# A change to a kernel

A Trainium2 kernel in Tile. Each change is traced through the code before it is run; then its result is given, and at the end why.

## The inputs

From the reference program:

~~~python
D_MODEL = 1024
BATCH = 1
SEQ = 256
DEPTH = 2
HEAD_DIM = 64
N_HEADS = D_MODEL // HEAD_DIM
HEADS_A = (N_HEADS * 3) // 8
HEADS_B = N_HEADS // 4
HEADS_C = N_HEADS - HEADS_A - HEADS_B
D_A = HEADS_A * HEAD_DIM
D_B = HEADS_B * HEAD_DIM
D_C = HEADS_C * HEAD_DIM
D_MIX = D_A + D_B + D_C
D_PROJ = 2 * D_A + 2 * D_B + 3 * D_C
CONV_A_WIDTH = 31
CONV_C_WIDTH = 3
CHUNK = 128
D_FF = 128 * ((8 * D_MODEL // 3 + 127) // 128)
RMS_EPS = 1e-6
LN_EPS = 1e-5
SPLITS = [int(s) for s in np.cumsum([D_A, D_A, D_B, D_B, D_C, D_C, D_C])[:-1]]
kernel_name = "hybrid_conformer_gmlp_shortconv_macaron"
_first_inputs = setup_inputs
_narrow_inputs = setup_inputs
~~~

The reference program's inputs, by name, type and shape:

~~~text
x: float32 [1, 256, 1024]
ffn1_norm: float32 [2, 1024]
ffn1_w_gate: float32 [2, 1024, 2816]
ffn1_w_up: float32 [2, 1024, 2816]
ffn1_w_down: float32 [2, 2816, 1024]
mix_norm: float32 [2, 1024]
w_in: float32 [2, 1024, 2432]
conv_a_w: float32 [2, 31, 384]
conv_a_b: float32 [2, 384]
ln_a_g: float32 [2, 384]
ln_a_b: float32 [2, 384]
ln_v_g: float32 [2, 256]
ln_v_b: float32 [2, 256]
w_s: float32 [2, 4, 128, 128]
b_s: float32 [2, 4, 128]
conv_c_w: float32 [2, 3, 384]
w_out: float32 [2, 1024, 1024]
ffn2_norm: float32 [2, 1024]
ffn2_w_gate: float32 [2, 1024, 2816]
ffn2_w_up: float32 [2, 1024, 2816]
ffn2_w_down: float32 [2, 2816, 1024]
final_norm: float32 [1024]
~~~

## The kernel

This version passes the check below.

~~~python
from contextlib import ExitStack
import concourse.bass as bass
import concourse.tile as tile
from concourse import mybir
from concourse.masks import make_identity
from concourse._compat import with_exitstack
F32 = mybir.dt.float32
F32R = mybir.dt.float32r
I32 = mybir.dt.int32
AF = mybir.ActivationFunctionType
ALU = mybir.AluOpType
PSUM = bass.MemoryType.PSUM
P = 128
L = 2
D = 1024
T = 256
DT = D // P
FF = 2816
FT = FF // P
NA, NB, NC = 3, 2, 3
NIN = 2 * NA + 2 * NB + 3 * NC
HB = 4
CHUNK = 128
NCH = T // CHUNK
WA = 31
WC = 3
RMS_EPS = 1e-6
LN_EPS = 1e-5
RSQRT_SEED = float(0x5F3759DF)
COL = {}
_n = 0
for _name, _w in (
    ("ffn1_norm", DT), ("mix_norm", DT), ("ffn2_norm", DT),
    ("conv_a_w", NA * WA), ("conv_a_b", NA), ("ln_a_g", NA), ("ln_a_b", NA),
    ("ln_v_g", NB), ("ln_v_b", NB), ("conv_c_w", NC * WC),
):
    COL[_name] = _n
    _n += _w
LCOLS = _n
NCOLS = L * LCOLS + DT
A_VAL, A_GATE, B_U, B_V = 0, NA, 2 * NA, 2 * NA + NB
C_B = 2 * NA + 2 * NB
C_C, C_X = C_B + NC, C_B + 2 * NC
IN_ORDER = [t for i in range(NA) for t in (A_GATE + i, A_VAL + i)]
IN_ORDER += [B_V + i for i in range(NB)] + [B_U + i for i in range(NB)]
IN_ORDER += [t for i in range(NC) for t in (C_C + i, C_X + i, C_B + i)]
PAGE_BLOCKS = 8
PAGE = PAGE_BLOCKS * P
PER_LOAD = 2
AHEAD = 8
BACK = 6
@with_exitstack
def hybrid_trunk(ctx, tc, x_t, par, w_st, b_s, wts, out):
    nc = tc.nc
    const = ctx.enter_context(tc.tile_pool(name="const", bufs=1))
    raws = ctx.enter_context(tc.tile_pool(name="raws", bufs=3))
    parts = ctx.enter_context(tc.tile_pool(name="parts", bufs=10))
    acts = ctx.enter_context(tc.tile_pool(name="acts", bufs=1))
    work = ctx.enter_context(tc.tile_pool(name="work", bufs=44))
    tmp = ctx.enter_context(tc.tile_pool(name="tmp", bufs=2))
    ps_mm = ctx.enter_context(tc.tile_pool(name="ps_mm", bufs=6, space=PSUM))
    ps_sm = ctx.enter_context(tc.tile_pool(name="ps_sm", bufs=2, space=PSUM))
    pages = []
    state = {"next": 0, "at": 0}
    n_pages = wts.shape[0] * PER_LOAD
    def load_pages():
        n = state["next"] // PER_LOAD
        raw = raws.tile([P, PER_LOAD, PAGE], F32, tag="raw", name=f"raw{n}")
        src = wts[n].rearrange("p (a c) -> p a c", c=PAGE)
        if n < 2:
            for i in range(PER_LOAD):
                nc.sync.dma_start(raw[:, i, :], src[:, i, :])
        else:
            nc.sync.dma_start(raw, src)
        for i in range(PER_LOAD):
            hi = parts.tile([P, PAGE], F32R, tag="hi", name=f"hi{n}_{i}")
            lo = parts.tile([P, PAGE], F32R, tag="lo", name=f"lo{n}_{i}")
            nc.scalar.copy(hi, raw[:, i, :])
            nc.vector.tensor_sub(lo, raw[:, i, :], hi)
            pages.append((hi, lo))
        state["next"] += PER_LOAD
    def weights(n):
        at = state["at"]
        state["at"] += n
        last = (at + n - 1) // PAGE_BLOCKS
        while state["next"] < min(last + 1 + AHEAD, n_pages):
            load_pages()
        got = []
        for i in range(at, at + n):
            hi, lo = pages[i // PAGE_BLOCKS]
            c = i % PAGE_BLOCKS * P
            got.append((hi[:, c:c + P], lo[:, c:c + P]))
        return got
    def mm(ps, w, act, ks, first, last):
        for k in ks:
            (wh, wl), (xh, xl) = w[k], act[k]
            nc.tensor.matmul(ps, wh, xh, start=k == first, stop=False)
            nc.tensor.matmul(ps, wh, xl, start=False, stop=False)
            nc.tensor.matmul(ps, wl, xh, start=False, stop=k == last)
    x = [acts.tile([P, T], F32, tag=f"x{d}", name=f"x{d}") for d in range(DT)]
    xall = x_t.rearrange("p (d t) -> p d t", t=T)
    par_sb = const.tile([P, NCOLS], F32, name="par_sb")
    nc.scalar.dma_start(par_sb, par)
    for d in range(DT):
        nc.scalar.dma_start(x[d], xall[:, d, :])
    ident = const.tile([P, P], F32, name="ident")
    make_identity(nc, ident)
    ones = const.tile([P, 1], F32, name="ones")
    nc.vector.memset(ones, 1.0)
    ones_sq = const.tile([P, P], F32, name="ones_sq")
    nc.gpsimd.memset(ones_sq, 1.0)
    wst = const.tile([P, L, HB, CHUNK], F32, name="wst")
    bsb = const.tile([P, L, NB, CHUNK], F32, name="bsb")
    apad = [const.tile([P, WA - 1 + T], F32, name=f"apad{i}") for i in range(NA)]
    zpad = [const.tile([P, WC - 1 + T], F32, name=f"zpad{i}") for i in range(NC)]
    for t, n in [(t, WA - 1) for t in apad] + [(t, WC - 1) for t in zpad]:
        nc.gpsimd.memset(t[:, :n], 0.0)
    def load_gating():
        nc.scalar.dma_start(wst, w_st)
        nc.gpsimd.affine_select(
            out=wst, in_=wst, pattern=[[0, L * HB], [1, CHUNK]],
            compare_op=ALU.is_ge, fill=0.0, base=0, channel_multiplier=-1,
        )
        for l in range(L):
            for h in range(HB):
                nc.scalar.dma_start(
                    bsb[(h % 2) * 64:(h % 2) * 64 + 64, l, h // 2, :],
                    b_s[l, h:h + 1, :].broadcast_to([64, CHUNK]),
                )
    def col(l, name, i):
        c = (L * LCOLS if name == "final_norm" else l * LCOLS + COL[name]) + i
        return par_sb[:, c:c + 1]
    def rsqrt_rows(ps, scale, eps, name):
        m = tmp.tile([P, 2], F32, tag="rs_m", name=f"{name}_m")
        nc.vector.tensor_scalar(m, ps, scale, eps, ALU.mult, ALU.add)
        yi = tmp.tile([P, 2], I32, tag="rs_i", name=f"{name}_i")
        nc.vector.tensor_scalar(yi, m.bitcast(I32), -0.5, RSQRT_SEED, ALU.mult, ALU.add)
        y = yi.bitcast(F32)
        for it in range(3):
            a = tmp.tile([P, 2], F32, tag="rs_a", name=f"{name}_a{it}")
            b = tmp.tile([P, 2], F32, tag="rs_b", name=f"{name}_b{it}")
            y2 = tmp.tile([P, 2], F32, tag="rs_y", name=f"{name}_y{it}")
            nc.vector.scalar_tensor_tensor(a, y, -0.5, y, ALU.mult, ALU.mult)
            nc.vector.tensor_mul(b, a, m)
            nc.vector.scalar_tensor_tensor(y2, b, 1.5, y, ALU.add, ALU.mult)
            y = y2
        pb = ps_sm.tile([P, T], F32, tag="sm", name=f"{name}_pb")
        for h in range(2):
            nc.tensor.matmul(
                pb[:, h * P:(h + 1) * P], y[:, h:h + 1].broadcast_to([P, P]), ident,
                start=True, stop=True,
            )
        return pb
    def token_sums(tiles, name):
        ps = ps_sm.tile([P, 2], F32, tag="sm", name=f"{name}_ps")
        for h in range(2):
            for n, t in enumerate(tiles):
                nc.tensor.matmul(
                    ps[:, h:h + 1], t[:, h * P:(h + 1) * P], ones,
                    start=n == 0, stop=n == len(tiles) - 1,
                )
        return ps
    class Norm:
        def __init__(self, l, name):
            self.l, self.name, self.act = l, name, {}
            self.id = f"{name}{l}"
            self.sums = []
        def feed(self, d, split=True):
            if split:
                g = col(self.l, self.name, d)
                xh = acts.tile([P, T], F32R, tag=f"xh{d}", name=f"{self.id}_xh{d}")
                xl = acts.tile([P, T], F32R, tag=f"xl{d}", name=f"{self.id}_xl{d}")
                nc.scalar.activation(xh, x[d], AF.Copy, scale=g)
                nc.vector.scalar_tensor_tensor(xl, x[d], g, xh, ALU.mult, ALU.subtract)
                self.act[d] = (xh, xl)
            tag, bufs = ("sq0", 2) if d == 0 else ("sq", 3)
            sq = tmp.tile([P, T], F32, tag=tag, bufs=bufs, name=f"{self.id}_sq{d}")
            nc.scalar.activation(sq, x[d], AF.Square)
            if d == 0 or d >= DT - 2:
                self.sums.append(sq)
            else:
                nc.vector.tensor_add(self.sums[0], self.sums[0], sq)
        def finish(self, want):
            ps = token_sums(self.sums, self.id)
            pb = rsqrt_rows(ps, 1.0 / D, RMS_EPS, self.id)
            got = []
            for n, (func, scale) in enumerate(want):
                r = tmp.tile([P, T], F32, tag=f"rb{n}", name=f"{self.id}_rb{n}")
                nc.scalar.activation(r, pb, func, scale=scale)
                got.append(r)
            return got
    def split_act(src, name):
        hi = work.tile([P, T], F32R, tag="w", name=f"{name}_h")
        lo = work.tile([P, T], F32R, tag="w", name=f"{name}_l")
        nc.scalar.copy(hi, src)
        nc.vector.tensor_sub(lo, src, hi)
        return hi, lo
    def lead(groups, act, n):
        out_ps = []
        for w, name in groups:
            ps = ps_mm.tile([P, T], F32, tag="mm", name=name)
            mm(ps, w, act, range(n - 1), 0, n - 1)
            out_ps.append(ps)
        for (w, _), ps in zip(groups, out_ps):
            mm(ps, w, act, [n - 1], 0, n - 1)
        return out_ps
    def ffn(l, s, norm, nxt):
        act = norm.act
        rb = rbh = None
        mid = {}
        early = {}
        for f in range(FT):
            nm = f"f{l}{s}_{f}"
            if f == 0:
                gs = []
                for ff in range(2):
                    w = weights(2 * DT)
                    gs += [(w[:DT], f"f{l}{s}_{ff}_pg"), (w[DT:], f"f{l}{s}_{ff}_pu")]
                pss = lead(gs, act, DT)
                early = {0: pss[:2], 1: pss[2:]}
                rb, rbh = norm.finish([(AF.Copy, 1.0), (AF.Copy, 0.5)])
            if f in early:
                pg, pu = early[f]
            else:
                w = weights(2 * DT)
                pg = ps_mm.tile([P, T], F32, tag="mm", name=f"{nm}_pg")
                mm(pg, w[:DT], act, range(DT), 0, DT - 1)
                pu = ps_mm.tile([P, T], F32, tag="mm", name=f"{nm}_pu")
                mm(pu, w[DT:], act, range(DT), 0, DT - 1)
            g = tmp.tile([P, T], F32, tag="g", name=f"{nm}_g")
            nc.vector.tensor_mul(g, pg, rb)
            sg = tmp.tile([P, T], F32, tag="sg", name=f"{nm}_sg")
            nc.scalar.activation(sg, g, AF.Silu)
            m = tmp.tile([P, T], F32, tag="m", name=f"{nm}_m")
            nc.vector.tensor_mul(m, pu, sg)
            mid[f] = split_act(m, nm)
        for d in range(DT):
            w = weights(FT)
            pd = ps_mm.tile([P, T], F32, tag="mm", name=f"f{l}{s}_pd{d}")
            mm(pd, w, mid, range(FT), 0, FT - 1)
            t = tmp.tile([P, T], F32, tag="t", name=f"f{l}{s}_t{d}")
            nc.vector.tensor_mul(t, pd, rbh)
            nc.vector.tensor_add(x[d], t, x[d])
            nxt.feed(d, split=nxt.name != "final_norm")
    def layer_norm(tiles, eps, name):
        n = len(tiles)
        psm = ps_sm.tile([P, T], F32, tag="sm", name=f"{name}_mean")
        for i, t in enumerate(tiles):
            nc.tensor.matmul(psm, ones_sq, t, start=i == 0, stop=i == n - 1)
        xc, sq = [], []
        for i, t in enumerate(tiles):
            c = work.tile([P, T], F32, tag="w", name=f"{name}_c{i}")
            nc.vector.scalar_tensor_tensor(c, psm, -1.0 / (n * P), t, ALU.mult, ALU.add)
            q = work.tile([P, T], F32, tag="w", name=f"{name}_q{i}")
            nc.scalar.activation(q, c, AF.Square)
            xc.append(c)
            sq.append(q)
        ps = token_sums(sq, name)
        return xc, rsqrt_rows(ps, 1.0 / (n * P), eps, name)
    def conv_ops(l, i, ap, c0, c1):
        taps = COL["conv_a_w"] + l * LCOLS + i * WA
        wt = [par_sb[:, taps + j:taps + j + 1] for j in range(WA)]
        yield lambda: nc.vector.tensor_scalar(
            c0, ap[:, 0:T], wt[0], col(l, "conv_a_b", i), ALU.mult, ALU.add)
        yield lambda: nc.vector.tensor_scalar(c1, ap[:, 1:1 + T], wt[1], None, ALU.mult)
        for j in range(2, WA):
            c = (c0, c1)[j % 2]
            yield lambda j=j, c=c: nc.vector.scalar_tensor_tensor(
                c, ap[:, j:j + T], wt[j], c, ALU.mult, ALU.add)
        yield lambda: nc.vector.tensor_add(c0, c0, c1)
    def mixer(l, norm, nxt):
        act = norm.act
        nm = f"m{l}"
        psd = {}
        conv, back = [], []
        def drain(n):
            for _ in range(min(n, len(back))):
                back.pop(0)()
        def proj(j):
            if j in psd:
                return psd.pop(j)
            ps = ps_mm.tile([P, T], F32, tag="mm", name=f"{nm}_p{j}")
            mm(ps, weights(DT), act, range(DT), 0, DT - 1)
            drain(BACK)
            return ps
        js = IN_ORDER[:4]
        gs = [(weights(DT), f"{nm}_p{j}") for j in js]
        psd = dict(zip(js, lead(gs, act, DT)))
        rb, rb2 = norm.finish([(AF.Copy, 1.0), (AF.Square, 1.0)])
        H = WA - 1
        for i in range(NA):
            pg, pv = proj(A_GATE + i), proj(A_VAL + i)
            g = tmp.tile([P, T], F32, tag="g", name=f"{nm}_ag{i}")
            nc.vector.tensor_mul(g, pg, rb)
            sg = tmp.tile([P, T], F32, tag="sg", name=f"{nm}_as{i}")
            nc.scalar.activation(sg, g, AF.Sigmoid)
            t = tmp.tile([P, T], F32, tag="m", name=f"{nm}_at{i}")
            nc.vector.tensor_mul(t, sg, rb)
            ap = apad[i]
            nc.vector.tensor_mul(ap[:, H:], pv, t)
            c0 = work.tile([P, T], F32, tag="w", name=f"{nm}_ac{i}0")
            c1 = work.tile([P, T], F32, tag="w", name=f"{nm}_ac{i}1")
            conv.append(c0)
            back.extend(conv_ops(l, i, ap, c0, c1))
        mix = {}
        vs = []
        for i in range(NB):
            pv = proj(B_V + i)
            g = tmp.tile([P, T], F32, tag="g", name=f"{nm}_bg{i}")
            nc.vector.tensor_mul(g, pv, rb)
            v = work.tile([P, T], F32, tag="w", name=f"{nm}_bv{i}")
            nc.scalar.activation(v, g, AF.Gelu_apprx_tanh)
            vs.append(v)
        us = []
        for i in range(NB):
            pu = proj(B_U + i)
            g = tmp.tile([P, T], F32, tag="g", name=f"{nm}_bh{i}")
            nc.vector.tensor_mul(g, pu, rb)
            u = work.tile([P, T], F32, tag="w", name=f"{nm}_bu{i}")
            nc.scalar.activation(u, g, AF.Gelu_apprx_tanh)
            us.append(u)
        xc, pr = layer_norm(vs, LN_EPS, f"{nm}_lv")
        vn = []
        for i in range(NB):
            y = work.tile([P, T], F32, tag="w", name=f"{nm}_by{i}")
            nc.vector.tensor_mul(y, pr, xc[i])
            v = work.tile([P, T], F32, tag="w", name=f"{nm}_bn{i}")
            nc.scalar.activation(v, y, AF.Identity, scale=col(l, "ln_v_g", i), bias=col(l, "ln_v_b", i))
            vn.append(v)
        vt = []
        for c in range(NCH):
            pt = ps_sm.tile([P, NB * P], F32, tag="sm", name=f"{nm}_pt{c}")
            for i in range(NB):
                nc.tensor.transpose(pt[:, i * P:(i + 1) * P], vn[i][:, c * CHUNK:(c + 1) * CHUNK], ident)
            t = work.tile([P, NB * P], F32, tag="w", name=f"{nm}_vt{c}")
            nc.scalar.copy(t, pt)
            vt.append(t)
        for i in range(NB):
            pz = ps_sm.tile([P, T], F32, tag="sm", name=f"{nm}_pz{i}")
            for c in range(NCH):
                for h in range(2):
                    hd = 2 * i + h
                    nc.tensor.matmul(
                        pz[h * 64:(h + 1) * 64, c * CHUNK:(c + 1) * CHUNK],
                        vt[c][:, hd * 64:(hd + 1) * 64], wst[:, l, hd, :],
                        start=True, stop=True,
                    )
            z = tmp.tile([P, T], F32, tag="t", name=f"{nm}_bz{i}")
            nc.vector.tensor_tensor(
                z.rearrange("p (c t) -> p c t", c=NCH),
                pz.rearrange("p (c t) -> p c t", c=NCH),
                bsb[:, l, i:i + 1, :].broadcast_to([P, NCH, CHUNK]),
                op=ALU.add,
            )
            b = work.tile([P, T], F32, tag="w", name=f"{nm}_bo{i}")
            nc.vector.tensor_mul(b, z, us[i])
            mix[NA + i] = split_act(b, f"{nm}_b{i}")
        HC = WC - 1
        for i in range(NC):
            pc, px = proj(C_C + i), proj(C_X + i)
            c = tmp.tile([P, T], F32, tag="g", name=f"{nm}_cc{i}")
            nc.vector.tensor_mul(c, pc, rb2)
            zp = zpad[i]
            nc.vector.tensor_mul(zp[:, HC:], px, c)
            ac = work.tile([P, T], F32, tag="w", name=f"{nm}_cv{i}")
            taps = COL["conv_c_w"] + l * LCOLS + i * WC
            wt = [par_sb[:, taps + j:taps + j + 1] for j in range(WC)]
            nc.vector.tensor_scalar(ac, zp[:, 0:T], wt[0], None, ALU.mult)
            for j in range(1, WC):
                nc.vector.scalar_tensor_tensor(ac, zp[:, j:j + T], wt[j], ac, ALU.mult, ALU.add)
            r = tmp.tile([P, T], F32, tag="t", name=f"{nm}_cr{i}")
            nc.vector.tensor_mul(r, ac, rb)
            pb = proj(C_B + i)
            o = work.tile([P, T], F32, tag="w", name=f"{nm}_co{i}")
            nc.vector.tensor_mul(o, pb, r)
            mix[NA + NB + i] = split_act(o, f"{nm}_c{i}")
        drain(len(back))
        xc, pr = layer_norm(conv, LN_EPS, f"{nm}_la")
        for i in range(NA):
            y = work.tile([P, T], F32, tag="w", name=f"{nm}_ay{i}")
            nc.vector.tensor_mul(y, pr, xc[i])
            a = work.tile([P, T], F32, tag="w", name=f"{nm}_ao{i}")
            nc.scalar.activation(a, y, AF.Silu, scale=col(l, "ln_a_g", i), bias=col(l, "ln_a_b", i))
            mix[i] = split_act(a, f"{nm}_a{i}")
        ks = list(range(NA, DT)) + list(range(NA))
        n_open = 5
        for d0 in range(0, DT, n_open):
            ds = range(d0, min(d0 + n_open, DT))
            pss, ws = {}, {}
            for part in (ks[:DT - NA], ks[DT - NA:]):
                for d in ds:
                    if d not in pss:
                        pss[d] = ps_mm.tile([P, T], F32, tag="mm", name=f"{nm}_po{d}")
                        ws[d] = weights(DT)
                    mm(pss[d], ws[d], mix, part, ks[0], ks[-1])
            for d in ds:
                nc.vector.tensor_add(x[d], pss[d], x[d])
                nxt.feed(d)
    n1 = Norm(0, "ffn1_norm")
    load_pages()
    for d in range(DT):
        n1.feed(d)
    for l in range(L):
        nm = Norm(l, "mix_norm")
        if l == 0:
            load_gating()
        ffn(l, 0, n1, nm)
        n2 = Norm(l, "ffn2_norm")
        mixer(l, nm, n2)
        n1 = Norm(l + 1, "ffn1_norm") if l + 1 < L else Norm(0, "final_norm")
        ffn(l, 1, n2, n1)
    (rb,) = n1.finish([(AF.Copy, 1.0)])
    ov = out.rearrange("p (d t) -> p d t", t=T)
    for d in range(DT):
        y = work.tile([P, T], F32, tag="w", name=f"y{d}")
        nc.vector.scalar_tensor_tensor(y, x[d], col(0, "final_norm", d), rb, ALU.mult, ALU.mult)
        nc.sync.dma_start(ov[:, d, :], y)
def _channels(a):
    import numpy as np
    a = a.reshape(-1, a.shape[-1] // P, P)
    return np.ascontiguousarray(a.transpose(2, 1, 0)).reshape(P, -1)
def _blocks(w):
    k, n = w.shape
    return w.reshape(k // P, P, n // P, P).transpose(2, 0, 1, 3)
def kernel(**inputs):
    import numpy as np
    import concourse.bacc as bacc
    from concourse.bass_utils import run_bass_kernel_spmd
    a = {k: np.asarray(v) for k, v in inputs.items()}
    x = a["x"][0]
    cols = []
    for l in range(L):
        for name in COL:
            cols.append(_channels(a[name][l]))
    cols.append(_channels(a["final_norm"]))
    stream = []
    for l in range(L):
        for s in (1, 2):
            g, u = _blocks(a[f"ffn{s}_w_gate"][l]), _blocks(a[f"ffn{s}_w_up"][l])
            stream += [np.stack([g, u], axis=1), _blocks(a[f"ffn{s}_w_down"][l])]
            if s == 1:
                stream += [_blocks(a["w_in"][l])[IN_ORDER], _blocks(a["w_out"][l])]
    wts = np.concatenate([b.reshape(-1, P, P) for b in stream])
    per = PER_LOAD * PAGE_BLOCKS
    wts = np.ascontiguousarray(wts.reshape(-1, per, P, P).transpose(0, 2, 1, 3))
    arrays = {
        "x_t": np.ascontiguousarray(x.reshape(T, DT, P).transpose(2, 1, 0)).reshape(P, DT * T),
        "par": np.ascontiguousarray(np.concatenate(cols, axis=1)),
        "w_st": np.ascontiguousarray(a["w_s"].transpose(3, 0, 1, 2)),
        "b_s": np.ascontiguousarray(a["b_s"]),
        "wts": wts.reshape(-1, P, per * P),
    }
    nc = bacc.Bacc("TRN2", target_bir_lowering=False, num_devices=1)
    args = [
        nc.dram_tensor(n, v.shape, mybir.dt.from_np(v.dtype), kind="ExternalInput").ap()
        for n, v in arrays.items()
    ]
    out = nc.dram_tensor("out", (P, DT * T), F32, kind="ExternalOutput").ap()
    with tile.TileContext(nc) as tc:
        hybrid_trunk(tc, *args, out)
    r = run_bass_kernel_spmd(nc, [arrays], core_ids=[0])
    y = np.asarray(r.results[0]["out"]).reshape(P, DT, T)
    return np.ascontiguousarray(y.transpose(2, 1, 0)).reshape(1, T, D)
~~~

## The check

Each version is built for the chip and then run in the instruction-level simulator with its race detector on. The run must end, and the outputs must be finite and agree with the reference within bounds. A version can fail by a data race, a semaphore race, a deadlock, NaN or inf, wrong values, a read of memory that it has not written, or a refusal by the build. The simulator fills memory that was never written with NaN and refuses most reads of bytes that still belong to an earlier tile. Tile gives a tile its slot at its first write; tiles of one tag take their slots in the order in which the code first writes them, while other ready work may be reordered; a deadlock over slots is found when the kernel is built.

## Change 1, to the kernel above

~~~diff
--- before.py
+++ after.py
@@ -47,44 +47,54 @@
 PAGE_BLOCKS = 8
 PAGE = PAGE_BLOCKS * P
 PER_LOAD = 2
-AHEAD = 8
+RAWS = 9
+HIS = 16
+AHEAD = 14
+LOAD_AHEAD = 2
+WORK = 30
+HALF = FT // 2
+N_OPEN = 5
 BACK = 6
 @with_exitstack
 def hybrid_trunk(ctx, tc, x_t, par, w_st, b_s, wts, out):
     nc = tc.nc
     const = ctx.enter_context(tc.tile_pool(name="const", bufs=1))
-    raws = ctx.enter_context(tc.tile_pool(name="raws", bufs=3))
-    parts = ctx.enter_context(tc.tile_pool(name="parts", bufs=10))
+    raws = ctx.enter_context(tc.tile_pool(name="raws", bufs=RAWS))
+    parts = ctx.enter_context(tc.tile_pool(name="parts", bufs=HIS))
     acts = ctx.enter_context(tc.tile_pool(name="acts", bufs=1))
-    work = ctx.enter_context(tc.tile_pool(name="work", bufs=44))
+    work = ctx.enter_context(tc.tile_pool(name="work", bufs=WORK))
     tmp = ctx.enter_context(tc.tile_pool(name="tmp", bufs=2))
     ps_mm = ctx.enter_context(tc.tile_pool(name="ps_mm", bufs=6, space=PSUM))
     ps_sm = ctx.enter_context(tc.tile_pool(name="ps_sm", bufs=2, space=PSUM))
     pages = []
-    state = {"next": 0, "at": 0}
+    loaded = []
+    state = {"split": 0, "at": 0}
     n_pages = wts.shape[0] * PER_LOAD
-    def load_pages():
-        n = state["next"] // PER_LOAD
-        raw = raws.tile([P, PER_LOAD, PAGE], F32, tag="raw", name=f"raw{n}")
-        src = wts[n].rearrange("p (a c) -> p a c", c=PAGE)
-        if n < 2:
-            for i in range(PER_LOAD):
-                nc.sync.dma_start(raw[:, i, :], src[:, i, :])
-        else:
-            nc.sync.dma_start(raw, src)
-        for i in range(PER_LOAD):
-            hi = parts.tile([P, PAGE], F32R, tag="hi", name=f"hi{n}_{i}")
-            lo = parts.tile([P, PAGE], F32R, tag="lo", name=f"lo{n}_{i}")
-            nc.scalar.copy(hi, raw[:, i, :])
-            nc.vector.tensor_sub(lo, raw[:, i, :], hi)
+    def load_to(n):
+        while len(loaded) * PER_LOAD < min(n, n_pages):
+            i = len(loaded)
+            raw = raws.tile([P, PER_LOAD, PAGE], F32R, tag="raw", name=f"raw{i}")
+            src = wts[i].bitcast(F32R).rearrange("p (a c) -> p a c", c=PAGE)
+            if i < 2:
+                for j in range(PER_LOAD):
+                    nc.sync.dma_start(raw[:, j, :], src[:, j, :])
+            else:
+                nc.sync.dma_start(raw, src)
+            loaded.append(raw)
+    def split_to(n):
+        while len(pages) < min(n, n_pages):
+            i = len(pages)
+            load_to(i + 1 + LOAD_AHEAD)
+            lo = loaded[i // PER_LOAD][:, i % PER_LOAD, :]
+            hi = parts.tile([P, PAGE], F32R, tag="hi", name=f"hi{i}")
+            nc.scalar.copy(hi, lo.bitcast(F32))
+            nc.vector.tensor_sub(lo, lo.bitcast(F32), hi)
             pages.append((hi, lo))
-        state["next"] += PER_LOAD
     def weights(n):
         at = state["at"]
         state["at"] += n
         last = (at + n - 1) // PAGE_BLOCKS
-        while state["next"] < min(last + 1 + AHEAD, n_pages):
-            load_pages()
+        split_to(last + 1 + AHEAD)
         got = []
         for i in range(at, at + n):
             hi, lo = pages[i // PAGE_BLOCKS]
@@ -206,42 +216,43 @@
         return out_ps
     def ffn(l, s, norm, nxt):
         act = norm.act
-        rb = rbh = None
-        mid = {}
         early = {}
-        for f in range(FT):
-            nm = f"f{l}{s}_{f}"
-            if f == 0:
-                gs = []
-                for ff in range(2):
+        gs = []
+        for f in range(2):
+            w = weights(2 * DT)
+            gs += [(w[:DT], f"f{l}{s}_{f}_pg"), (w[DT:], f"f{l}{s}_{f}_pu")]
+        pss = lead(gs, act, DT)
+        early = {0: pss[:2], 1: pss[2:]}
+        rb, rbh = norm.finish([(AF.Copy, 1.0), (AF.Copy, 0.5)])
+        for half in range(2):
+            fs = range(half * HALF, (half + 1) * HALF)
+            mid = []
+            for f in fs:
+                nm = f"f{l}{s}_{f}"
+                if f in early:
+                    pg, pu = early[f]
+                else:
                     w = weights(2 * DT)
-                    gs += [(w[:DT], f"f{l}{s}_{ff}_pg"), (w[DT:], f"f{l}{s}_{ff}_pu")]
-                pss = lead(gs, act, DT)
-                early = {0: pss[:2], 1: pss[2:]}
-                rb, rbh = norm.finish([(AF.Copy, 1.0), (AF.Copy, 0.5)])
-            if f in early:
-                pg, pu = early[f]
-            else:
-                w = weights(2 * DT)
-                pg = ps_mm.tile([P, T], F32, tag="mm", name=f"{nm}_pg")
-                mm(pg, w[:DT], act, range(DT), 0, DT - 1)
-                pu = ps_mm.tile([P, T], F32, tag="mm", name=f"{nm}_pu")
-                mm(pu, w[DT:], act, range(DT), 0, DT - 1)
-            g = tmp.tile([P, T], F32, tag="g", name=f"{nm}_g")
-            nc.vector.tensor_mul(g, pg, rb)
-            sg = tmp.tile([P, T], F32, tag="sg", name=f"{nm}_sg")
-            nc.scalar.activation(sg, g, AF.Silu)
-            m = tmp.tile([P, T], F32, tag="m", name=f"{nm}_m")
-            nc.vector.tensor_mul(m, pu, sg)
-            mid[f] = split_act(m, nm)
-        for d in range(DT):
-            w = weights(FT)
-            pd = ps_mm.tile([P, T], F32, tag="mm", name=f"f{l}{s}_pd{d}")
-            mm(pd, w, mid, range(FT), 0, FT - 1)
-            t = tmp.tile([P, T], F32, tag="t", name=f"f{l}{s}_t{d}")
-            nc.vector.tensor_mul(t, pd, rbh)
-            nc.vector.tensor_add(x[d], t, x[d])
-            nxt.feed(d, split=nxt.name != "final_norm")
+                    pg = ps_mm.tile([P, T], F32, tag="mm", name=f"{nm}_pg")
+                    mm(pg, w[:DT], act, range(DT), 0, DT - 1)
+                    pu = ps_mm.tile([P, T], F32, tag="mm", name=f"{nm}_pu")
+                    mm(pu, w[DT:], act, range(DT), 0, DT - 1)
+                g = tmp.tile([P, T], F32, tag="g", name=f"{nm}_g")
+                nc.vector.tensor_mul(g, pg, rb)
+                sg = tmp.tile([P, T], F32, tag="sg", name=f"{nm}_sg")
+                nc.scalar.activation(sg, g, AF.Silu)
+                m = tmp.tile([P, T], F32, tag="m", name=f"{nm}_m")
+                nc.vector.tensor_mul(m, pu, sg)
+                mid.append(split_act(m, nm))
+            for d in range(DT):
+                w = weights(HALF)
+                pd = ps_mm.tile([P, T], F32, tag="mm", name=f"f{l}{s}_pd{d}_{half}")
+                mm(pd, w, mid, range(HALF), 0, HALF - 1)
+                t = tmp.tile([P, T], F32, tag="t", name=f"f{l}{s}_t{d}_{half}")
+                nc.vector.tensor_mul(t, pd, rbh)
+                nc.vector.tensor_add(x[d], t, x[d])
+                if half:
+                    nxt.feed(d, split=nxt.name != "final_norm")
     def layer_norm(tiles, eps, name):
         n = len(tiles)
         psm = ps_sm.tile([P, T], F32, tag="sm", name=f"{name}_mean")
@@ -260,9 +271,8 @@
     def conv_ops(l, i, ap, c0, c1):
         taps = COL["conv_a_w"] + l * LCOLS + i * WA
         wt = [par_sb[:, taps + j:taps + j + 1] for j in range(WA)]
-        yield lambda: nc.vector.tensor_scalar(
-            c0, ap[:, 0:T], wt[0], col(l, "conv_a_b", i), ALU.mult, ALU.add)
-        yield lambda: nc.vector.tensor_scalar(c1, ap[:, 1:1 + T], wt[1], None, ALU.mult)
+        nc.scalar.activation(c0, ap[:, 0:T], AF.Identity, scale=wt[0], bias=col(l, "conv_a_b", i))
+        nc.scalar.activation(c1, ap[:, 1:1 + T], AF.Copy, scale=wt[1])
         for j in range(2, WA):
             c = (c0, c1)[j % 2]
             yield lambda j=j, c=c: nc.vector.scalar_tensor_tensor(
@@ -383,7 +393,7 @@
             nc.scalar.activation(a, y, AF.Silu, scale=col(l, "ln_a_g", i), bias=col(l, "ln_a_b", i))
             mix[i] = split_act(a, f"{nm}_a{i}")
         ks = list(range(NA, DT)) + list(range(NA))
-        n_open = 5
+        n_open = N_OPEN
         for d0 in range(0, DT, n_open):
             ds = range(d0, min(d0 + n_open, DT))
             pss, ws = {}, {}
@@ -397,7 +407,7 @@
                 nc.vector.tensor_add(x[d], pss[d], x[d])
                 nxt.feed(d)
     n1 = Norm(0, "ffn1_norm")
-    load_pages()
+    split_to(2)
     for d in range(DT):
         n1.feed(d)
     for l in range(L):
@@ -437,7 +447,9 @@
     for l in range(L):
         for s in (1, 2):
             g, u = _blocks(a[f"ffn{s}_w_gate"][l]), _blocks(a[f"ffn{s}_w_up"][l])
-            stream += [np.stack([g, u], axis=1), _blocks(a[f"ffn{s}_w_down"][l])]
+            gu, dn = np.stack([g, u], axis=1), _blocks(a[f"ffn{s}_w_down"][l])
+            for half in (slice(0, HALF), slice(HALF, FT)):
+                stream += [gu[half], dn[:, half]]
             if s == 1:
                 stream += [_blocks(a["w_in"][l])[IN_ORDER], _blocks(a["w_out"][l])]
     wts = np.concatenate([b.reshape(-1, P, P) for b in stream])
@@ -450,7 +462,7 @@
         "b_s": np.ascontiguousarray(a["b_s"]),
         "wts": wts.reshape(-1, P, per * P),
     }
-    nc = bacc.Bacc("TRN2", target_bir_lowering=False, num_devices=1)
+    nc = bacc.Bacc("TRN2", target_bir_lowering=False, num_devices=1, dynamic_dma_scratch_size=1024)
     args = [
         nc.dram_tensor(n, v.shape, mybir.dt.from_np(v.dtype), kind="ExternalInput").ap()
         for n, v in arrays.items()
~~~

### Trace

**Step 1. The hunks.**
- Constants: `RAWS = 9`, `HIS = 16`, `AHEAD = 14`, `LOAD_AHEAD = 2`, `WORK = 30`, `HALF = 11`. Pools `raws`, `parts` and `work` change size. Tag "lo" disappears.
- Loader: `load_pages` becomes `load_to` plus `split_to`. The `raw` tile becomes F32R, its source becomes `wts[i].bitcast(F32R)`, and `lo` is computed in place in `raw`.
- `ffn`: two halves of 11 feature tiles, with `mid` a list, and `x[d]` updated once per half.
- `conv_ops`: the first two taps move to ScalarE and are issued at once.
- `n_open = N_OPEN` (still 5), and `split_to(2)` at the start.
- Host: the weight stream is ordered by halves. `dynamic_dma_scratch_size=1024` is new.

**Step 2. Stream order.** `gu` has shape (22, 2, 8, P, P), so `gu[half]` gives 11·16 = 176 blocks, 22 pages. `dn` has shape (8, 22, P, P), so `dn[:, half]` gives 88 blocks, 11 pages, d-major. The device takes 11 × `weights(16)`, then 8 × `weights(11)`, the same order. One ffn is 66 pages, `w_in` 19 and `w_out` 8. A layer is 159 pages and both make 318, which is 159 loads of two. Indices agree.

**Step 3. The ffn values.** Does updating `x[d]` in half 0 spoil half 1? The gate and up matmuls read `act`, the separate `xh`/`xl` tiles, and `rb`, `rbh` come from `norm.finish` before either half. `nxt.feed` runs only under `if half:`, after the second addition. In `mm(pd, w, mid, range(HALF), 0, HALF - 1)`, k runs 0 to 10, start at 0 and stop at 10, and `mid` has 11 entries. The sum of the two halves is the old result.

**Step 4. Slots of "hi".** The first `weights(16)` has last = 1 and calls `split_to(16)`: pages 0..15 fill 16 slots. The second has last = 3 and calls `split_to(18)`, so pages 16 and 17 need two earlier slots freed. The releasing matmuls come later in the code but need only pages 0..3 and `act`, all obtainable, and ready work may be reordered past the waiting copy. In the output projection, with last = d4, page d4+14 needs page d4−2 freed. That needs part two of the projection and `mix[0..2]`, neither of which uses a later page. No cycle.

**Step 5. Slots of "raw".** Page 15 calls `load_to(18)`, which is nine loads. Page 17 calls `load_to(20)`, so raw9 waits for a freed tile, the first being raw0 (pages 0, 1), released by the same early matmuls. For even last, the top pair is last+16, last+17, and the pair freed is last−2, last−1. The sync queue carries nothing else until the final stores. No cycle.

**Step 6. Slots of "w".** An ffn half holds 22 tiles. Half 1 takes eight more and then waits for half 0's down matmuls, already emitted. In the mixer `back.extend(conv_ops(...))` exhausts the generator, so six conv tiles are first written early. Does tile 31 (`cv1`) deadlock? With slots drawn from a free pool, the long-lived tiles then are six conv and four `mix` ones, and many of the others are dead. By the second layer norm ten `mix` tiles, the conv tiles and a few temporaries stay below 30. Closed on the free pool.

**Step 7. Conv taps.** `nc.scalar.activation(c0, ap[:, 0:T], AF.Identity, scale=wt[0], bias=...)` reads `ap` columns 0..255. The first 30 were memset and the rest were written by the `tensor_mul` just above. Tap 2 accumulates into `c0` and tap 3 into `c1`, both initialised. The Trainium skill's ScalarE page allows a per-partition scale and bias, so the operands are legal.

**Step 8. SBUF bytes per partition.**
- const, rounded to 32 B: 1152+512+32+512+4096+2048+3·1152+3·1056 = 14976.
- raws 9·8192 = 73728; parts 16·4096 = 65536; acts 24·1024 = 24576; work 30720.
- tmp: 320+2048+3072+4096+8192 = 17728.

The total is 227264. Active size is 229376, and less 1024 of scratch 228352 remains. It fits by about 1,000 bytes, if the scratch argument counts bytes per partition. No DMA is issued from GpSimd, so the small scratch starves nothing.

**Step 9. The split arithmetic.** `nc.scalar.copy(hi, lo.bitcast(F32))` reads the raw weight, and `nc.vector.tensor_sub(lo, lo.bitcast(F32), hi)` overwrites it at the same addresses. The copy precedes the overwrite through the dependency on `hi`. Input and output coincide exactly, with no shift, so no partial overlap arises. The matmul's `wl` is then written by VectorE as F32R. Values hold.

**Step 10. The DMA operands.** The destination is now `raw = raws.tile([P, PER_LOAD, PAGE], F32R, ...)` and the source is `wts[i].bitcast(F32R)`. The issue is `nc.sync.dma_start(raw[:, j, :], src[:, j, :])` for i < 2 and `nc.sync.dma_start(raw, src)` after. Do equal dtypes on both sides make this a plain copy? The Trainium skill's page "DMA: Bandwidth & Descriptors" says otherwise. A float32r source is taken as float32, so a float32r destination counts as a cast whatever the source is called. It ties a casting DMA to the GpSimd queue and says the restriction is enforced when the kernel is built. `nc.sync` is the hardware path.

The bitcast on the source therefore does not help, since it is read back as float32. The destination is not bitcast to F32 in either call: `raw[:, j, :]` and `raw` carry F32R. In the version before, `raw` was F32 on both sides, and F32R tiles were written only by compute engines. The first weight load, from `split_to(2)` through `load_to(3)`, already meets the rule.

**Step 11. Weighing.** The cast on the sync queue is met while the instructions are being traced, at the first weight load, before any slot or space question. It does not depend on schedule. The second risk is the space margin of about 1,000 bytes, which would also be a build refusal. Data order, slots and values hold as traced. The forecast is that the builder refuses the DMA into an F32R tile from `nc.sync`. The remaining doubt is whether the builder lets a matching float32r pair through as plain bytes.

Verdict before the run: the build refuses it (chance of passing: 16 in 100).

### Result

The version was refused by the build.

~~~text
ValueError: only gpsimd can initiate dmas that cast (dtypes that differ, or float32r to float32r), but attempted to cast in_=AP(tensor=DRamTensorHandle(name='wts', shape=VecI64([159, 128, 2048]), dtype=dt.float32r, base_partition=0, manual_sbuf_range=None, manual_base_name=None, donated_from=None), offset=0, ap=[[2048, 128], [1, 1024]], const_val=None, runtime_checks=(), dep_tracking_offset=None) to out=AP(tensor=Tile(name='raw0_120', shape=VecI64([128, 2, 1024]), dtype=dt.float32r, base_partition=0, manual_sbuf_range=None, manual_base_name=None, donated_from=None), offset=0, ap=[[2048, 128], [1, 1024]], const_val=None, runtime_checks=(), dep_tracking_offset=None)
  line 472, in kernel: hybrid_trunk(tc, *args, out)
  line 410, in hybrid_trunk: split_to(2)
  line 87, in split_to: load_to(i + 1 + LOAD_AHEAD)
  line 80, in load_to: nc.sync.dma_start(raw[:, j, :], src[:, j, :])
~~~

## Trying a fix

Step 10 found this fault: the refused operands are `wts`, viewed as float32r with 2048 columns, and `raw0_120`, a [128, 2, 1024] float32r tile, at line 80. Both sides of both weight loads must be float32; no other printed DMA uses float32r.

~~~diff
--- before.py
+++ after.py
@@ -75,10 +75,10 @@
             i = len(loaded)
             raw = raws.tile([P, PER_LOAD, PAGE], F32R, tag="raw", name=f"raw{i}")
-            src = wts[i].bitcast(F32R).rearrange("p (a c) -> p a c", c=PAGE)
+            src = wts[i].rearrange("p (a c) -> p a c", c=PAGE)
             if i < 2:
                 for j in range(PER_LOAD):
-                    nc.sync.dma_start(raw[:, j, :], src[:, j, :])
+                    nc.sync.dma_start(raw[:, j, :].bitcast(F32), src[:, j, :])
             else:
-                nc.sync.dma_start(raw, src)
+                nc.sync.dma_start(raw.bitcast(F32), src)
             loaded.append(raw)
     def split_to(n):
~~~

Both loads become plain float32 copies, while `tensor_sub` still writes the float32r `lo` that the matmuls read, so no slot or byte is added. The hidden risks are the space margin of about 1,000 bytes, the 30 slots of tag "w", and a possible objection to a float32r tile first filled as float32. The slot counts close with a free pool, so passing is more likely than not. Chance of passing: 72 in 100.

The patched version was refused by the build.

~~~text
DOES NOT COMPILE: [INTERNAL_ERROR] [NCC_INLA001] Unhandled exception with message: === BIR verification failed ===
Reason: Instruction output is consumed by FP32r matmult I-262 but is not rounded to FP32r
Instruction: I-121
Opcode: DMACopy
Instruction Source: (DMACopy: I-121)Source Kernel "kernel:"File "kernel.py",line 80
Output index: 0
Argument AP:
Access Pattern: [[2048,128],[1,1024]]
Offset: 0
Memory Location: {raw0_120}@SB<0,16128>(128x8192)#Internal DebugInfo: <raw0_120||[128, 2, 1024]>
[cut]
~~~

### A second try, on top of the first

The first fault is gone, but the patch fell short and another check that the refused cast hid now shows. The message names the DMA at line 80, I-121, writing `raw0_120` at offset 0, and float32r matmul I-262 as its consumer; the rest is cut. `split_to` makes `lo` a view of `raw`, so the matmuls read a location that also has an unrounded writer. The rounded `tensor_sub` written over the same bytes did not satisfy the verifier. The change's in-place `lo` set this off. A repair can give `lo` a separate float32r tile, written only by VectorE, and leave `raw` float32. A float32r load from GpSimd could round away what `lo` must keep. Space needs 3 raws and 14 pages per tag: 24576 + 114688 = 139264 bytes, as before; `AHEAD` becomes 12.

~~~diff
--- before.py
+++ after.py
@@ -48,7 +48,7 @@
 PAGE = PAGE_BLOCKS * P
 PER_LOAD = 2
-RAWS = 9
-HIS = 16
-AHEAD = 14
+RAWS = 3
+HIS = 14
+AHEAD = 12
 LOAD_AHEAD = 2
 WORK = 30
@@ -74,11 +74,11 @@
         while len(loaded) * PER_LOAD < min(n, n_pages):
             i = len(loaded)
-            raw = raws.tile([P, PER_LOAD, PAGE], F32R, tag="raw", name=f"raw{i}")
+            raw = raws.tile([P, PER_LOAD, PAGE], F32, tag="raw", name=f"raw{i}")
             src = wts[i].rearrange("p (a c) -> p a c", c=PAGE)
             if i < 2:
                 for j in range(PER_LOAD):
-                    nc.sync.dma_start(raw[:, j, :].bitcast(F32), src[:, j, :])
+                    nc.sync.dma_start(raw[:, j, :], src[:, j, :])
             else:
-                nc.sync.dma_start(raw.bitcast(F32), src)
+                nc.sync.dma_start(raw, src)
             loaded.append(raw)
     def split_to(n):
@@ -86,8 +86,9 @@
             i = len(pages)
             load_to(i + 1 + LOAD_AHEAD)
-            lo = loaded[i // PER_LOAD][:, i % PER_LOAD, :]
+            raw = loaded[i // PER_LOAD][:, i % PER_LOAD, :]
             hi = parts.tile([P, PAGE], F32R, tag="hi", name=f"hi{i}")
-            nc.scalar.copy(hi, lo.bitcast(F32))
-            nc.vector.tensor_sub(lo, lo.bitcast(F32), hi)
+            lo = parts.tile([P, PAGE], F32R, tag="lo", name=f"lo{i}")
+            nc.scalar.copy(hi, raw)
+            nc.vector.tensor_sub(lo, raw, hi)
             pages.append((hi, lo))
     def weights(n):
~~~

Every location that a float32r matmul reads is again written only by rounding compute instructions, as in the passing kernel. The space total stays 227264 bytes. Page last+12 still waits for page last-2, whose matmuls use no later page, and a raw tile is freed by its two splits, so 3 slots cover the load ahead. What remains is the 30 slots of tag "w" and values the simulator has not yet checked. Chance of passing: 88 in 100.

The patched version passed the check.

The pass confirms that an F32 `raw` and a separate `lo` satisfy both build checks, with 30 work slots; the patched version was not run on a chip. It cures the fault for the check, giving up in-place `lo`, nine raws and two pages of lookahead. "Written only by VectorE" is too strict: ScalarE writes `hi`. "Must be float32" also: the first message allows gpsimd casts. By arithmetic, two raws with 15 parts per tag need the same bytes.

## Why change 1 failed

Two build rules decide. The DMA skill page states the first: a float32r destination always casts, and casts belong to GpSimd. The verifier's message gives the second: output that a float32r matmul consumes has to be rounded to float32r, and a plain load into the matmul's tile is not. Before the change, an F32 `raw` met the first, and separate `hi` and `lo` tiles written by compute engines met the second.

On a chip. The build refuses this version, so no program exists and nothing reaches a chip.

The trace in hindsight. Step 10 decided the first refusal, with the right line, queue and rule. Its remark that the destination is not bitcast to F32 points at a repair that the first try showed to be too little.

Step 9 missed what led to the second fault: it notes that VectorE writes `wl` as F32R, but not that the load writes the same tile, which a plain float32 load, as in the first try, leaves unrounded.

Step 5 is false in "Page 17 calls `load_to(20)`, so raw9 waits": page 16 already calls `load_to(19)`, and 9 · 2 = 18 < 19 asks for raw9.

Step 6 is false in "six conv and four `mix` ones": before `cv1`, `mix` holds three pairs, so six tiles, and 66 of the 90 queued conv operations are already issued, so two of the six conv tiles have had their last use. Its close also takes slots from a free pool without showing it; the patched version's pass with the same 30 work slots fits that.

The first result settles step 11's doubt about a matching float32r pair. The patched version keeps the scratch argument and the total of 227264 bytes, so step 8's fit holds there. No version with in-place `lo` and nine raw slots reached a passing run.

To carry over. When a change retypes a DMA's tile to float32r, check the issuing queue even if both sides carry that dtype: the builder counts it as a cast and allows it from gpsimd only. Then check every writer of a tile that a float32r matmul reads: a plain load into it from a kernel input, like `wts` here, is refused as unrounded, even when a rounded result later overwrites it.
